# A change to a kernel

A Trainium2 kernel in raw Bass. Each change is traced through the code before it is run; then its result is given, and at the end why.

## The inputs

From the reference program:

~~~python
D_MODEL = 2048
BATCH = 1
SEQ = 512
DEPTH = 1
CHUNK = 64
N_MIXERS = 2
HEAD_DIM = 128
N_HEADS = D_MODEL // HEAD_DIM
Q_BLOCK = 128
POOL_WINDOWS = (2, 4, 8, 16)
N_POOL_GROUPS = len(POOL_WINDOWS)
POOL_GROUP = D_MODEL // N_POOL_GROUPS
D_FF = -(-8 * D_MODEL // (3 * 256)) * 256
N_FOX_LAYERS = (DEPTH + N_MIXERS - 1) // N_MIXERS
N_POOL_LAYERS = DEPTH // N_MIXERS
RMS_EPS = 1e-6
NEG_INF = -1e30
kernel_name = "fox_pool_hybrid_encoder"
_drawn_inputs = setup_inputs
def setup_inputs(seed: int = 0) -> dict:
    key = jax.random.key(seed)
    ks = jax.random.split(key, 13)
    f32 = jnp.float32
    D = D_MODEL
    x = jax.random.normal(ks[0], (BATCH, SEQ, D), f32)
    mix_norm_g = 1.0 + 0.02 * jax.random.normal(ks[1], (DEPTH, D), f32)
    ffn_norm_g = 1.0 + 0.02 * jax.random.normal(ks[2], (DEPTH, D), f32)
    fox_w_in = jax.random.normal(ks[3], (N_FOX_LAYERS, D, 3 * D + N_HEADS), f32) * D ** -0.5
    fox_b_f = 2.0 + 0.5 * jax.random.normal(ks[4], (N_FOX_LAYERS, N_HEADS), f32)
    fox_q_norm_g = 1.0 + 0.02 * jax.random.normal(ks[5], (N_FOX_LAYERS, HEAD_DIM), f32)
    fox_k_norm_g = 1.0 + 0.02 * jax.random.normal(ks[6], (N_FOX_LAYERS, HEAD_DIM), f32)
    fox_w_out = jax.random.normal(ks[7], (N_FOX_LAYERS, D, D), f32) * D ** -0.5
    pool_w = jax.random.normal(ks[8], (N_POOL_LAYERS, N_POOL_GROUPS, POOL_GROUP, POOL_GROUP), f32) * POOL_GROUP ** -0.5
    pool_b = 0.01 * jax.random.normal(ks[9], (N_POOL_LAYERS, D), f32)
    pool_scale = 1.0 + 0.02 * jax.random.normal(ks[10], (N_POOL_LAYERS, D), f32)
    ffn_w_gate_up = jax.random.normal(ks[11], (DEPTH, D, 2 * D_FF), f32) * D ** -0.5
    ffn_w_down = jax.random.normal(ks[12], (DEPTH, D_FF, D), f32) * D_FF ** -0.5
    return {"x": x, "mix_norm_g": mix_norm_g, "ffn_norm_g": ffn_norm_g,
            "fox_w_in": fox_w_in, "fox_b_f": fox_b_f, "fox_q_norm_g": fox_q_norm_g,
            "fox_k_norm_g": fox_k_norm_g, "fox_w_out": fox_w_out,
            "pool_w": pool_w, "pool_b": pool_b, "pool_scale": pool_scale,
            "ffn_w_gate_up": ffn_w_gate_up, "ffn_w_down": ffn_w_down}
def setup_inputs(seed=0):
    import zlib
    import numpy as np
    out = dict(_drawn_inputs(seed))
    spreads = {}
    factors = {'mix_norm_g': 4.2, 'ffn_norm_g': 4.006, 'fox_q_norm_g': 7.391, 'fox_k_norm_g': 8.0}
    for name, (base, spread) in spreads.items():
        noise = np.random.default_rng([zlib.crc32(name.encode()), seed]).standard_normal(out[name].shape)
        drawn = base * np.exp(spread * noise) if base else spread * noise
        out[name] = __import__('jax').numpy.asarray(drawn.astype(out[name].dtype))
    for name, factor in factors.items():
        out[name] = (out[name] * factor).astype(out[name].dtype)
    return out
~~~

## The kernel

This version passes the check below. Parts that the changes do not touch are left out, as marked.

~~~python
from contextlib import ExitStack
import numpy as np
import concourse.bass as bass
from concourse import mybir
P = 128
F32 = mybir.dt.float32
F32R = mybir.dt.float32r
ALU = mybir.AluOpType
ACT = mybir.ActivationFunctionType
AX = mybir.AxisListType
EPS = 1e-6
NEG_INF = -1e30
BIG = 3.0e38
def encoder_layer(nc, x, mix_g, ffn_g, w_in, b_f, g_q, g_k, w_out, w_gu, w_down, y):
    S, D = x.shape
    NH = b_f.shape[1]
    HD = g_q.shape[1]
    FF = w_down.shape[0]
    NT = S // P
    KU = 4
    KG = D // (KU * P)
    NK = D // P
    CW = 512
    HW = S // 2
    ND = D // CW
    NP = FF // CW
    QKV = 3 * HD
    assert NT == 4 and KG == 4 and ND == 4 and HD == P and S == CW and NH == 16 and FF % CW == 0
    U_OUT = KG * NH
    U_FFN = U_OUT + KG * ND
    B_OUT, B_FFN = 4 * NH, 4 * NH + 4 * ND
    OFF = [0, 128, 384, 768]
    SW = 1280
    NSTEP = FF // (2 * P)
    BLOCKS = [8, 7, 7]
    FIRST = [0, 8, 15]
    R_DOWN = NP
    NR = NP + 2 * len(BLOCKS)
    ROUND_K = [8] * NP + [k for k in BLOCKS for _ in range(2)]
    BASE = [sum(2 * k for k in ROUND_K[:r]) for r in range(NR + 1)]
    UNITS = [(r, g, j) for r in range(NR) for g in range(2) for j in range(ROUND_K[r])]
    NU = len(UNITS)
    LANDED, HI_COUNT, T_COUNT = [], [], []
# ... lines 44 to 50 left out
        HI_COUNT.append(his)
    A11, A12, S4, S2, S1, S3, A22, A21 = range(8)
    dram_c = nc.dram_tensor("c_scratch", (NH, S), F32, kind="Internal").ap()
    dram_forms = nc.dram_tensor("forms_scratch", (NSTEP, P, 2, 7, HW), F32, kind="Internal").ap()
    dram_x1 = nc.dram_tensor("x1_scratch", (ND, P, NT, CW), F32, kind="Internal").ap()
    ctx = ExitStack()
    with ctx:
        def at(name, offset, shape, dt=F32):
            return nc.alloc_sbuf_tensor_at(name, shape, dt, offset=offset)
        def sem(name):
            return ctx.enter_context(nc.semaphore(name))
        AREA_A = 16512
        AREA_W = AREA_A + 8 * 14336
        AREA_S = AREA_W + 57344
        AREA_C = AREA_S + 32768
        a_form = at("a_form", AREA_A, [P, 8, 2, 7, HW], F32R)
        work_r = at("work_r", AREA_A, [P, 11 * 512], F32R)
        qT_hi, kT_hi = work_r[:, 0:512], work_r[:, 512:1024]
        qT_lo, kT_lo = work_r[:, 1024:1536], work_r[:, 1536:2048]
        v_hi = work_r[:, 2048:2560].rearrange("p (t c) -> p t c", t=NT)
# ... lines 71 to 95 left out
        fa_x = at("fa_x", AREA_W + 32768 + 16384, [P, 8, HW])
        rows = at("rows", AREA_S, [P, ND, NT, CW])
        fa_a = at("fa_a", AREA_S, [P, 8, HW])
        fa_a_lo = at("fa_a_lo", AREA_S, [P, 8, HW], F32R)
        c_one = at("c_one", AREA_S, [P, 2, CW])
        u_two = at("u_two", AREA_S + 4096, [P, 2, CW])
        fa_b = at("fa_b", AREA_S + 8192, [P, 8, HW])
        fa_b_lo = at("fa_b_lo", AREA_S + 8192, [P, 8, HW], F32R)
        c_neg = at("c_neg", AREA_S + 8192, [P, 2, CW])
        h_top = at("h_top", AREA_S + 16384, [P, 2, CW])
        h_bot = at("h_bot", AREA_S + 20480, [P, 2, CW])
        hs_hi = at("hs_hi", AREA_S + 24576, [P, 7, HW], F32R)
        place = [AREA_C]
        def small(name, shape, dt=F32):
            n = 4
            for s in shape[1:]:
                n *= s
            offset = place[0]
            place[0] += -(-n // 32) * 32
            assert place[0] <= 229344
            return at(name, offset, shape, dt)
# ... lines 117 to 137 left out
        def a_hi(k):
            return act_t[:, k // KU, 0, k % KU, :]
        def a_lo(k):
            return act_t[:, k // KU, 1, k % KU, :]
        G = [ctx.enter_context(nc.psum_tensor(f"gemm{i}", [P, CW], F32)) for i in range(4)]
        X = [ctx.enter_context(nc.psum_tensor(f"aux{i}", [P, CW], F32)) for i in range(4)]
        bank_a, bank_b, bank_c, bank_d = X[0:2], G[0:2], G[2:4], X[2:4]
# ... lines 145 to 174 left out
        x1_stored = [sem(f"x1_stored{d}") for d in range(ND)]
# ... lines 176 to 184 left out
        p6_read, p5_read, p7_read, p4_read = (sem("p6_read"), sem("p5_read"),
                                              sem("p7_read"), sem("p4_read"))
        c22_done, c12_done = sem("c22_done"), sem("c12_done")
        silu_top, silu_bot, hidden_done = sem("silu_top"), sem("silu_bot"), sem("hidden_done")
        hidden_tr, hidden_read = sem("hidden_tr"), sem("hidden_read")
        hs_hi_done, hs_lo_done = sem("hs_hi_done"), sem("hs_lo_done")
        hs_hi_stored, hs_lo_stored = sem("hs_hi_stored"), sem("hs_lo_stored")
        first_ld = [sem(f"first_forms_loaded{j}") for j in range(8)]
        second_ld = [sem(f"second_forms_loaded{j}") for j in range(8)]
        base_done = sem("base_done")
        x1_p12, x4_p1, x2_p5, x4_p7 = sem("x1_p12"), sem("x4_p1"), sem("x2_p5"), sem("x4_p7")
        c_out = sem("c_out")
        f32 = lambda ap: ap.bitcast(F32)
        x_cols = x.rearrange("(t p) (d c) -> d p t c", p=P, c=CW)
        y_cols = y.rearrange("(t p) (d c) -> d p t c", p=P, c=CW)
        rows_flat = rows[:].rearrange("p d t c -> p (d t c)")
        def landed(pair, j, in_proj):
            n = pair + j // 2 + 1
            return 48 * n if in_proj else 16 * n + 32 * (U_OUT // 2)
        def fixed(n):
            return isinstance(n, int)
        def wait_product(engine, r, second, nth):
            last = 7 if second else 5
            if nth == last:
                engine.wait_ge(unit_done, BASE[r] + ROUND_K[r] * (2 if second else 1))
            else:
                engine.wait_ge(product_done, 12 * r + (5 if second else 0) + nth + 1)
        block = ctx.enter_context(nc.Block())
        @block.sync
        def _(sp):
            def load(pair, j, dst, src):
                if not (fixed(pair) and 2 * pair + j < 2):
                    sp.wait_ge(w_lo_done, 2 * (2 * pair + j - 1))
                sp.dma_start(dst, src).then_inc(w_ld[j % 2], 16)
            w_in_v = w_in[:, 0:3 * D].rearrange("(g k p) (s c) -> g p k s c", k=KU, p=P, c=D)
            w_out_v = w_out.rearrange("(g k p) (d c) -> d g p k c", k=KU, p=P, c=CW)
            def load_in(h, kg):
                for s in range(3):
                    load(2 * h, kg, w_raw[:, kg % 2, :, s * HD:(s + 1) * HD],
                         w_in_v[kg, :, :, s, bass.ts(h, HD)])
            def load_c(h):
                if not (fixed(h) and h == 0):
                    sp.wait_ge(bias_done, h)
                sp.dma_start(c_key[:], dram_c[bass.ds(h, 1), :].broadcast_to((P, S)))\
                    .then_inc(ckey_ld, 16)
# ... lines 230 to 250 left out
            def store_x1(d):
                sp.wait_ge(bank_free, B_OUT + NT * (d + 1))
                sp.dma_start(dram_x1[d], rows[:, d]).then_inc(x1_stored[d], 16)
# ... lines 254 to 262 left out
            w_down_v = w_down.rearrange("(g r i p) (c x) -> g i p r c x", r=2, i=2, p=P, c=2)
            def load_forms(b, g, j):
                step = FIRST[b] + j
                sp.wait_ge(hs_hi_stored, 16 * (step + 1))
                sp.wait_ge(hs_lo_stored, 16 * (step + 1))
                if g == 0:
                    sp.dma_start(f32(a_form[:, j, :, 0:3]), dram_forms[step][:, :, 0:3])\
                        .then_inc(first_ld[j], 16)
                else:
                    sp.dma_start(f32(a_form[:, j, :, 3:7]), dram_forms[step][:, :, 3:7])\
                        .then_inc(second_ld[j], 16)
            for n in range(NU):
                r, g, j = UNITS[n]
                s = n % 4
# ... lines 277 to 293 left out
                            .then_inc(f_ld[s], 16)
                if n == 3:
                    store_x1(ND - 1)
                if n >= 4:
                    r0, g0, j0 = UNITS[n - 4]
                    b = (r0 - R_DOWN) // 2 + 1
                    if (r0 == R_DOWN - 1 or r0 > R_DOWN and (r0 - R_DOWN) % 2 == 1) \
                            and b < len(BLOCKS) and j0 < BLOCKS[b]:
                        load_forms(b, g0, j0)
                if n == BASE[R_DOWN] + 8:
                    sp.wait_ge(hidden_tr, 4 * NP)
                    sp.dma_start(rows[:, 2], dram_x1[2]).then_inc(x1_ld[2], 16)
                if n == BASE[R_DOWN] + 9:
                    sp.wait_ge(hs_lo_stored, 16 * (NSTEP - 1))
                    sp.dma_start(rows[:, 0], dram_x1[0]).then_inc(x1_ld[0], 16)
                if n == BASE[R_DOWN] + 18:
                    sp.wait_ge(hs_lo_stored, 16 * NSTEP)
                    sp.dma_start(rows[:, 1], dram_x1[1]).then_inc(x1_ld[1], 16)
                    sp.wait_ge(hs_hi_stored, 16 * NSTEP)
                    sp.dma_start(rows[:, 3], dram_x1[3]).then_inc(x1_ld[3], 16)
            for n in range(2):
                r = NR - 2 + n
                sp.wait_ge(x1_p12, r - R_DOWN + 1)
                sp.dma_start(y_cols[n][:, 0:2], rows[:, n, 0:2]).then_inc(y_stored, 16)
                sp.wait_ge(p5_read, 2 * r + 2)
                sp.dma_start(y_cols[2 + n][:, 2:4], rows[:, 2 + n, 2:4]).then_inc(y_stored, 16)
                sp.wait_ge(c_out, 4 * n + 2)
                sp.dma_start(y_cols[2 + n][:, 0:2], rows[:, 2 + n, 0:2]).then_inc(y_stored, 16)
                for t in range(2):
                    sp.wait_ge(c_out, 4 * n + 3 + t)
                    sp.dma_start(y_cols[n][:, 2 + t], rows[:, n, 2 + t]).then_inc(y_stored, 16)
            sp.wait_ge(y_stored, 16 * 2 * 5)
        def on_its_own(engine):
            engine.sem_inc(waited, 1)
# ... lines 328 to 410 left out
        def _(pe):
            mm = nc.tensor.matmul
            def three(out, a_hi, a_lo, b_hi, b_lo, first, last):
                mm(out, a_hi, b_hi, start=first, stop=False)
                mm(out, a_hi, b_lo, start=False, stop=False)
                return mm(out, a_lo, b_hi, start=False, stop=last)
            def wait_unit(pair, j):
                pe.wait_ge(w_lo_done, 2 * (2 * pair + j) + 2)
# ... lines 419 to 470 left out
            ATTN = {0: [("qk", 0), ("qk", 1)], 1: [("qk", 2)], 2: [("qk", 3)], 4: [("scores",)],
                    9: [("prob",)], 11: [("v",)]}
            ATTN_SECOND = {0: [("qk", 0)], 1: [("qk", 1)], 2: [("qk", 2)], 3: [("qk", 3)],
                           5: [("scores",)], 10: [("prob",)], 12: [("v",)]}
            ATTN_LAST = {0: [("qk", 0), ("qk", 1)], 1: [("qk", 2)], 2: [("qk", 3)], 3: [("scores",)],
# ... lines 476 to 520 left out
            def x_split(kg):
                return lambda k: pe.wait_ge(tr_lo, KU * kg + k + 1)
# ... lines 523 to 536 left out
            def keep_warm(n):
                for _ in range(n):
                    mm(G[1][:], causal_r[:, 0:P], causal_r[:], start=True, stop=True)
# ... lines 540 to 578 left out
            def product(n, form, weights, banks, wait_free, last):
                r, g, j = UNITS[n]
                hi, lo = f_hi[:, n % 3, weights], f_lo[:, n % 4, weights]
                for t in range(2):
                    if j == 0:
                        wait_free(r, t)
                    st_hi = a_form[:, j, 0, form, bass.ts(t, P)]
                    st_lo = a_form[:, j, 1, form, bass.ts(t, P)]
                    mm(banks[t][:], st_hi, hi, start=j == 0, stop=False)
                    mm(banks[t][:], st_hi, lo, start=False, stop=False)
                    i = mm(banks[t][:], st_lo, hi, start=False, stop=j == ROUND_K[r] - 1)
                    if last and t == 1:
                        i.then_inc(unit_done, 1)
                    elif j == ROUND_K[r] - 1:
                        i.then_inc(product_done, 1)
            def free_p1(r, t):
                if r > 0:
                    pe.wait_ge(p6_read, 2 * (r - 1) + t + 1)
            def free_p2(r, t):
                if r > 0:
                    pe.wait_ge(p7_read, 2 * (r - 1) + t + 1)
                else:
                    pe.wait_ge(bank_free, B_FFN)
            def free_p3(r, t):
                if r > 0:
                    pe.wait_ge(p4_read, 2 * (r - 1) + t + 1)
# ... lines 605 to 611 left out
            def free_p6(r, t):
                pe.wait_ge(p1_read, 2 * r + t + 1)
            def free_p7(r, t):
                pe.wait_ge(p2_read, 2 * r + t + 1)
            def free_p4(r, t):
                pe.wait_ge(p3_read, 2 * r + t + 1)
# ... lines 618 to 628 left out
            for n in range(NU):
# ... lines 630 to 632 left out
                if r == 0 and g == 0:
                    pe.wait_ge(aform_lo, j + 1)
                if r >= R_DOWN and (r - R_DOWN) % 2 == 0:
                    pe.wait_ge((second_ld if g else first_ld)[j], 16 * (b + 1))
                if g == 0:
                    product(n, A11, 0, bank_a, free_p1, False)
                    product(n, A12, 1, bank_b, free_p2, False)
# ... lines 640 to 654 left out
        def _(act):
# ... lines 656 to 674 left out
            def transposed_hi(n, kg, i):
                act.wait_ge(tr_done, n + KU * kg + i + 1)
                a.activation(a_hi(KU * kg + i), X[i][:], ACT.Copy,
                             scale=gain[:, n + KU * kg + i:n + KU * kg + i + 1]).then_inc(tr_hi, 1)
            def x_squares(d, t):
                if t == 0:
                    act.wait_ge(x_ld[d], 16)
                squares(NT * d + t, d, t)
            def x1_squares(d, t):
                act.wait_ge(bank_free, B_OUT + NT * d + t + 1)
                squares(NT * ND + NT * d + t, d, t)
            def squares(n, d, t):
                if n >= 2:
                    act.wait_ge(ssx_done, n - 1)
                a.activation(junk_act[:, n % 2], rows[:, d, t, :], ACT.Square, accum_out=ss_x[:, t, d:d + 1])\
                    .then_inc(ssx_done, 1)
            def evac(h, t):
                act.wait_ge(slot_done, 4 * (KG * h + KG - 1) + t + 1)
                a.activation(v_hi[:, t], G[t][:, 2 * HD:QKV], ACT.Copy, scale=rms_x[:, t:t + 1])
                a.activation(qk_raw[:, t, :], G[t][:, 0:2 * HD], ACT.Copy).then_inc(evac_act, 1)
            def qk_split(h):
                act.wait_ge(qk_tr, h + 1)
                a.activation(qT_hi, X[0][:], ACT.Copy, scale=gain_q[:]).then_inc(qk_hi, 1)
                a.activation(kT_hi, X[1][:], ACT.Copy, scale=gain[:, 2 * NK + 1:2 * NK + 2])\
                    .then_inc(qk_hi, 1)
# ... lines 700 to 705 left out
            def prob_split(h):
                for n, (bank, o, w) in enumerate(((X[1], 0, 512), (X[2], 512, 384), (X[3], 896, 384))):
                    act.wait_ge(pT_done, 3 * h + n + 1)
                    a.activation(pT_hi[:, o:o + w], bank[:, 0:w], ACT.Copy).then_inc(pT_hi_done, 1)
            def out_read(h):
                act.wait_ge(o_done, h + 1)
                a.activation(rows_flat[:, bass.ts(h, S)], X[0][:], ACT.Copy).then_inc(o_read, 1)
# ... lines 713 to 818 left out
            def weights_hi(n):
                r, g, j = UNITS[n]
                if n < 2:
                    act.wait_ge(slot_done, 4 * (U_OUT + 15 + n))
                elif n == 2:
                    act.wait_ge(aform_lo, 6)
                else:
                    act.wait_ge(unit_done, n - 2)
                if g == 0:
                    act.wait_ge(f_ld[n % 4], LANDED[n])
                    a.activation(f_hi[:, n % 3, 0:3], f_raw[:, n % 4, 0:3], ACT.Copy).then_inc(f_hi_done, 1)
                else:
                    act.wait_ge(t_step, 3 * T_COUNT[n] + 1)
                    a.activation(f_hi[:, n % 3, 0:2], f_raw[:, n % 4, 0:2], ACT.Copy).then_inc(f_hi_done, 1)
            def weights_hi_rest(n):
                act.wait_ge(t_step, 3 * T_COUNT[n] + 3)
                a.activation(f_hi[:, n % 3, 2:4], f_raw[:, n % 4, 2:4], ACT.Copy).then_inc(f_hi_done, 1)
            def read_p1(r):
                dst = u_two if r < R_DOWN else junk_act
                if r == 0:
                    act.wait_ge(x1_stored[0], 16)
                    act.wait_ge(aform_lo, 7)
                elif r < R_DOWN:
                    act.wait_ge(hs_lo_stored, 16 * (2 * r - 1))
                elif r > R_DOWN:
                    act.wait_ge(x4_p1, r - R_DOWN)
                for t in range(2):
                    wait_product(act, r, False, t)
                    a.activation(dst[:, t], bank_a[t][:], ACT.Copy).then_inc(p1_read, 1)
            def read_p3(r):
                if r == 0:
# ... lines 850 to 853 left out
            def gate_top(r):
                if r == 0:
                    act.wait_ge(rms2_done, 1)
                for t in range(2):
                    act.wait_ge(p2_read, 2 * r + t + 1)
                    a.activation(c_one[:, t], c_one[:, t], ACT.Silu, scale=rms_x[:, t:t + 1])\
                        .then_inc(silu_top, 1)
            def gate_bot(r):
                for t in range(2):
                    act.wait_ge(p4_read, 2 * r + t + 1)
                    a.activation(u_two[:, t], u_two[:, t], ACT.Silu, scale=rms_x[:, 2 + t:3 + t])\
                        .then_inc(silu_bot, 1)
            def hidden_forms(r, i):
                fa = (fa_a, fa_b)[i]
                for half, pair in ((0, slice(0, 8, 7)), (1, slice(1, 7, 5))):
                    act.wait_ge(hidden_tr, 4 * (r - 1) + 2 * i + half + 1)
                    a.activation(fa[:, pair], bank_d[half][:].rearrange("p (b c) -> p b c", b=2), ACT.Copy)\
                        .then_inc(hidden_read, 1)
            def hidden_hi(r, i):
                step = 2 * (r - 1) + i
                act.wait_ge(form_done, 8 + step + 1)
                if step == 0:
                    act.wait_ge(x1_stored[3], 16)
                else:
                    act.wait_ge(hs_hi_stored, 16 * step)
                    act.wait_ge(hs_lo_done, step)
                a.activation(hs_hi[:], (fa_a, fa_b)[i][:, 0:7], ACT.Copy).then_inc(hs_hi_done, 1)
            def store_hi(r, i):
                step = 2 * (r - 1) + i
                act.wait_ge(hs_hi_done, step + 1)
                act.dma_start(dram_forms[step][:, 0], f32(hs_hi[:])).then_inc(hs_hi_stored, 16)
            def store_lo(r, i):
                step = 2 * (r - 1) + i
                act.wait_ge(hs_lo_done, step + 1)
                act.dma_start(dram_forms[step][:, 1], f32((fa_a_lo, fa_b_lo)[i][:, 0:7]))\
                    .then_inc(hs_lo_stored, 16)
            x1_squares(ND - 1, 3)
            weights_hi(0)
            weights_hi(1)
            for n in range(NU):
# ... lines 894 to 896 left out
                if g == 0:
                    if j == 0 and hidden:
                        gate_bot(r - 1)
                    if j == 5 and hidden:
                        store_hi(r, 0)
                else:
                    if j == 1 and hidden:
                        store_hi(r, 1)
                if n + 2 < NU:
                    weights_hi(n + 2)
                if g == 0 and last:
# ... lines 908 to 912 left out
                if g == 0:
# ... lines 914 to 920 left out
                    if j == 3 and hidden:
                        hidden_forms(r, 0)
                    if j == 4 and hidden:
                        hidden_hi(r, 0)
                        hidden_forms(r, 1)
                    if j == 5 and hidden:
                        store_lo(r, 0)
                    if j == 6 and hidden:
                        hidden_hi(r, 1)
                else:
                    if j == 2 and r < R_DOWN:
                        gate_top(r)
                    if j == 5 and hidden:
                        store_lo(r, 1)
        @block.vector
        def _(dve):
            v = nc.vector
# ... lines 938 to 947 left out
            def scaled_lo(out, src, scale, hi):
                return v.scalar_tensor_tensor(out, src, scale, f32(hi), ALU.mult, ALU.subtract)
# ... lines 950 to 954 left out
            def row_sums(n):
                dve.wait_ge(ssx_done, NT * ND * (n + 1))
                v.tensor_reduce(ss_sum[:], ss_x[:], AX.X, ALU.add).then_inc(sum_done, 1)
# ... lines 958 to 1080 left out
            def block_sums(nth, fa):
                v.tensor_tensor(fa[:, S1], fa[:, A21], fa[:, A22], ALU.subtract).then_inc(form_step, 1)
                v.tensor_tensor(fa[:, S3], fa[:, A11], fa[:, A21], ALU.subtract).then_inc(form_step, 1)
                dve.wait_ge(form_step, 3 * nth + 1)
                v.tensor_tensor(fa[:, S2], fa[:, S1], fa[:, A11], ALU.subtract).then_inc(form_step, 1)
                dve.wait_ge(form_step, 3 * nth + 3)
                v.tensor_tensor(fa[:, S4], fa[:, A12], fa[:, S2], ALU.add).then_inc(form_done, 1)
            def form_sums(q, fa):
                dve.wait_ge(xform_read, 2 * q + 2)
                block_sums(q, fa)
            def form_lo(q, fa):
                dve.wait_ge(aform_hi, q + 1)
                v.tensor_tensor(a_form[:, q, 1], fa[:, 0:7], f32(a_form[:, q, 0]), ALU.subtract)\
                    .then_inc(aform_lo, 1)
            def x1_add(d, t):
                if t == 0:
                    dve.wait_ge(x_ld[d], 32)
                dve.wait_ge(slot_done, 4 * (U_OUT + KG * d + KG - 1) + t + 1)
                v.tensor_tensor(rows[:, d, t, :], G[t][:], rows[:, d, t, :], ALU.add).then_inc(bank_free, 1)
# ... lines 1100 to 1134 left out
            def weights_lo(n):
                g = UNITS[n][1]
                dve.wait_ge(f_hi_done, HI_COUNT[n])
                v.tensor_tensor(f_lo[:, n % 4, 0:3 + g], f_raw[:, n % 4, 0:3 + g],
                                f32(f_hi[:, n % 3, 0:3 + g]), ALU.subtract).then_inc(f_lo_done, 1)
            def sums_t1_t3(n):
                dve.wait_ge(f_ld[n % 4], LANDED[n])
                f = f_raw[:, n % 4]
                v.tensor_tensor(f[:, 0:2], f[:, 0:2], f[:, 1:4:2], ALU.add).then_inc(t_step, 1)
            def sums_t2_t4(n):
                f = f_raw[:, n % 4]
                dve.wait_ge(t_step, 3 * T_COUNT[n] + 1)
                v.tensor_tensor(f[:, 3], f[:, 0], f[:, 3], ALU.add).then_inc(t_step, 1)
                dve.wait_ge(t_step, 3 * T_COUNT[n] + 2)
                v.tensor_tensor(f[:, 2], f[:, 3], f[:, 2], ALU.add).then_inc(t_step, 1)
            def read_p2(r):
                for t in range(2):
                    dve.wait_ge(p1_read, 2 * r + t + 1)
                    wait_product(dve, r, False, 2 + t)
                    v.tensor_tensor(c_one[:, t], bank_b[t][:], u_two[:, t], ALU.add).then_inc(p2_read, 1)
            def second_pass_read(r):
                if r == 0:
                    dve.wait_ge(x1_stored[2], 16)
                else:
                    dve.wait_ge(hs_lo_stored, 16 * 2 * r)
                for t in range(2):
                    wait_product(dve, r, True, t)
                    v.tensor_tensor(u_two[:, t], bank_a[t][:], u_two[:, t], ALU.add).then_inc(p6_read, 1)
                for t in range(2):
                    dve.wait_ge(p6_read, 2 * r + t + 1)
                    wait_product(dve, r, True, 2 + t)
                    v.tensor_tensor(h_bot[:, t], bank_d[t][:], u_two[:, t], ALU.subtract).then_inc(p5_read, 1)
                for t in range(2):
                    dve.wait_ge(p5_read, 2 * r + t + 1)
                    wait_product(dve, r, True, 4 + t)
                    v.tensor_tensor(c_neg[:, t], bank_b[t][:], h_bot[:, t], ALU.subtract).then_inc(c22_done, 1)
                    v.tensor_tensor(u_two[:, t], bank_b[t][:], u_two[:, t], ALU.add).then_inc(p7_read, 1)
                for t in range(2):
                    dve.wait_ge(p7_read, 2 * r + t + 1)
                    wait_product(dve, r, True, 6 + t)
                    v.tensor_tensor(u_two[:, t], bank_c[t][:], u_two[:, t], ALU.add).then_inc(p4_read, 1)
# ... lines 1176 to 1186 left out
            def hidden_bot(r):
                for t in range(2):
                    dve.wait_ge(c22_done, 2 * r + t + 1)
                    dve.wait_ge(silu_bot, 2 * r + t + 1)
                    v.scalar_tensor_tensor(h_bot[:, t], c_neg[:, t], rms_neg[:, 2 + t:3 + t], u_two[:, t],
                                           ALU.mult, ALU.mult).then_inc(hidden_done, 1)
            def hidden_sums(r, i):
                step = 2 * (r - 1) + i
                dve.wait_ge(hidden_read, 2 * step + 2)
                block_sums(8 + step, (fa_a, fa_b)[i])
            def hidden_lo(r, i, forms, signals):
                dve.wait_ge(hs_hi_done, 2 * (r - 1) + i + 1)
                out, src = ((fa_a_lo, fa_a), (fa_b_lo, fa_b))[i]
                last = v.tensor_tensor(out[:, forms], src[:, forms], f32(hs_hi[:, forms]), ALU.subtract)
                if signals:
                    last.then_inc(hs_lo_done, 1)
            def add_p2_p3(r):
                n = (r - R_DOWN) % 2
                if r < R_DOWN + 2:
                    dve.wait_ge(x1_ld[n], 16)
                for t in range(2):
                    wait_product(dve, r, False, 2 + t)
                    v.tensor_tensor(rows[:, n, t], bank_b[t][:], rows[:, n, t], ALU.add).then_inc(p2_read, 1)
                if r < R_DOWN + 2:
                    dve.wait_ge(base_done, 2 * n + 2)
                for t in range(2):
                    wait_product(dve, r, False, 4 + t)
                    v.tensor_tensor(rows[:, 2 + n, t], bank_c[t][:], rows[:, 2 + n, t], ALU.add)\
                        .then_inc(p3_read, 1)
            def add_p1(r):
                n = (r - R_DOWN) % 2
                dve.wait_ge(p1_read, 2 * r + 2)
                dve.wait_ge(p2_read, 2 * r + 2)
                x1, x4 = rows[:, n, 0:2], rows[:, 2 + n, 2:4]
                v.tensor_tensor(x1, x1, junk_act[:], ALU.add).then_inc(x1_p12, 1)
                v.tensor_tensor(x4, junk_act[:], x4, ALU.subtract).then_inc(x4_p1, 1)
            def down_read(r):
                n = (r - R_DOWN) % 2
                dve.wait_ge(x4_p1, r - R_DOWN + 1)
                for t in range(2):
                    wait_product(dve, r, True, t)
                    x4 = rows[:, 2 + n, 2 + t]
                    v.tensor_tensor(x4, bank_a[t][:], x4, ALU.add).then_inc(p6_read, 1)
                for t in range(2):
                    wait_product(dve, r, True, 2 + t)
                    x2 = rows[:, n, 2 + t]
                    v.tensor_tensor(x2, bank_d[t][:], x2, ALU.add).then_inc(x2_p5, 1)
                for t in range(2):
                    dve.wait_ge(p6_read, 2 * r + t + 1)
                    wait_product(dve, r, True, 4 + t)
                    x4, x3 = rows[:, 2 + n, 2 + t], rows[:, 2 + n, t]
                    v.tensor_tensor(x4, bank_b[t][:], x4, ALU.add).then_inc(x4_p7, 1)
                    v.tensor_tensor(x3, bank_b[t][:], x3, ALU.add).then_inc(p7_read, 1)
            def add_p4(r):
                n = (r - R_DOWN) % 2
                for t in range(2):
                    dve.wait_ge(x2_p5, 2 * (r - R_DOWN) + t + (1 if r < NR - 1 else 3))
                    wait_product(dve, r, True, 6 + t)
                    x2 = rows[:, n, 2 + t]
                    i = v.tensor_tensor(x2, bank_c[t][:], x2, ALU.add)
                    if r < NR - 1:
                        i.then_inc(p4_read, 1)
                    else:
                        i.then_inc(c_out, 1)
            def finish_x4(r):
                n = (r - R_DOWN) % 2
                for t in range(2):
                    dve.wait_ge(x4_p7, 2 * (r - R_DOWN) + t + 1)
                    x4 = rows[:, 2 + n, 2 + t]
                    v.tensor_tensor(x4, bank_d[t][:], x4, ALU.subtract).then_inc(p5_read, 1)
            def last_sums(r):
                n = (r - R_DOWN) % 2
                for t in range(2):
                    dve.wait_ge(p5_read, 2 * r + t + 1)
                    dve.wait_ge(p7_read, 2 * r + t + 1)
                    x3, x4 = rows[:, 2 + n, t], rows[:, 2 + n, 2 + t]
                    v.tensor_tensor(x3, x3, x4, ALU.add).then_inc(c_out, 1)
            def last_bottom(r):
                n = (r - R_DOWN) % 2
                for t in range(2):
                    x2, x4 = rows[:, n, 2 + t], rows[:, 2 + n, 2 + t]
                    if r < NR - 1:
                        dve.wait_ge(p4_read, 2 * r + t + 1)
                        v.tensor_tensor(x2, x2, x4, ALU.subtract).then_inc(c_out, 1)
                    else:
                        dve.wait_ge(x2_p5, 2 * (r - R_DOWN) + t + 1)
                        v.tensor_tensor(x2, x2, x4, ALU.subtract).then_inc(x2_p5, 1)
            x1_add(ND - 1, 3)
            weights_lo(0)
            for n in range(NU):
                r, g, j = UNITS[n]
                hidden = 1 <= r <= R_DOWN
                last = j == ROUND_K[r] - 1
                sums = n + 2 < NU and UNITS[n + 2][1] == 1
                if sums:
                    sums_t1_t3(n + 2)
                if n + 1 < NU:
                    weights_lo(n + 1)
                if sums:
                    sums_t2_t4(n + 2)
                if g == 0:
                    if r == 0:
# ... lines 1289 to 1296 left out
                    if hidden:
# ... lines 1298 to 1302 left out
                            hidden_bot(r - 1)
                        if j == 3:
                            hidden_sums(r, 0)
                        if j == 4:
                            hidden_lo(r, 0, slice(0, 7), True)
                        if j == 5:
                            hidden_sums(r, 1)
                    if r > R_DOWN:
                        if j == 0:
                            finish_x4(r - 1)
                        if r == NR - 1 and j == 1:
                            last_sums(r - 1)
                        if r == NR - 1 and j == 2:
# ... lines 1316 to 1319 left out
                        else:
                            add_p2_p3(r)
                else:
                    if r >= R_DOWN and j == 1:
                        add_p1(r)
                    if hidden and j == 3:
                        hidden_lo(r, 1, slice(0, 3), False)
                    if hidden and j == 4:
                        hidden_lo(r, 1, slice(3, 7), True)
                    if last and r < R_DOWN:
                        second_pass_read(r)
                    if last and r >= R_DOWN:
                        down_read(r)
                        if r < NR - 1:
                            add_p4(r)
                        else:
                            finish_x4(r)
                            last_sums(r)
                            last_bottom(r)
                            add_p4(r)
_INS = ["x", "mix_norm_g", "ffn_norm_g", "fox_w_in", "fox_b_f", "fox_q_norm_g", "fox_k_norm_g",
        "fox_w_out", "ffn_w_gate_up", "ffn_w_down"]
def kernel(**inputs):
    import concourse.bacc as _bacc
    from concourse.bass_utils import run_bass_kernel_spmd as _run
    nc = _bacc.Bacc("TRN2", target_bir_lowering=False, num_devices=1)
    arrays, aps = {}, {}
    for name in _INS:
        a = np.ascontiguousarray(inputs[name])
        if a.ndim == 3:
            a = a[0]
        arrays[f"in_{name}"] = a
        aps[name] = nc.dram_tensor(f"in_{name}", a.shape, mybir.dt.from_np(a.dtype),
                                   kind="ExternalInput").ap()
    shape = arrays["in_x"].shape
    y = nc.dram_tensor("out_y", shape, F32, kind="ExternalOutput").ap()
    encoder_layer(nc, *[aps[n] for n in _INS], y)
    r = _run(nc, [arrays], core_ids=[0])
    return r.results[0]["out_y"].reshape(inputs["x"].shape)
~~~

## The check

Each version is built for the chip and then run in the instruction-level simulator with its race detector on. The run must end, and the outputs must be finite and agree with the reference within bounds. A version can fail by a data race, a semaphore race, a deadlock, NaN or inf, wrong values, a read of memory that it has not written, or a refusal by the build. The simulator fills memory that was never written with NaN and refuses most reads of bytes that still belong to an earlier tile.

## Change 1, to the kernel above

~~~diff
--- before.py
+++ after.py
@@ -51,7 +51,7 @@
         HI_COUNT.append(his)
     A11, A12, S4, S2, S1, S3, A22, A21 = range(8)
     dram_c = nc.dram_tensor("c_scratch", (NH, S), F32, kind="Internal").ap()
-    dram_forms = nc.dram_tensor("forms_scratch", (NSTEP, P, 2, 7, HW), F32, kind="Internal").ap()
+    dram_forms = nc.dram_tensor("forms_scratch", (NSTEP, P, 7, HW), F32, kind="Internal").ap()
     dram_x1 = nc.dram_tensor("x1_scratch", (ND, P, NT, CW), F32, kind="Internal").ap()
     ctx = ExitStack()
     with ctx:
@@ -64,6 +64,7 @@
         AREA_S = AREA_W + 57344
         AREA_C = AREA_S + 32768
         a_form = at("a_form", AREA_A, [P, 8, 2, 7, HW], F32R)
+        a_raw = [at(f"a_raw{j}", AREA_A + 14336 * j + 7168, [P, 7, HW]) for j in range(8)]
         work_r = at("work_r", AREA_A, [P, 11 * 512], F32R)
         qT_hi, kT_hi = work_r[:, 0:512], work_r[:, 512:1024]
         qT_lo, kT_lo = work_r[:, 1024:1536], work_r[:, 1536:2048]
@@ -96,15 +97,12 @@
         fa_x = at("fa_x", AREA_W + 32768 + 16384, [P, 8, HW])
         rows = at("rows", AREA_S, [P, ND, NT, CW])
         fa_a = at("fa_a", AREA_S, [P, 8, HW])
-        fa_a_lo = at("fa_a_lo", AREA_S, [P, 8, HW], F32R)
         c_one = at("c_one", AREA_S, [P, 2, CW])
         u_two = at("u_two", AREA_S + 4096, [P, 2, CW])
         fa_b = at("fa_b", AREA_S + 8192, [P, 8, HW])
-        fa_b_lo = at("fa_b_lo", AREA_S + 8192, [P, 8, HW], F32R)
-        c_neg = at("c_neg", AREA_S + 8192, [P, 2, CW])
+        c_neg = at("c_neg", AREA_S + 24576, [P, 2, CW])
         h_top = at("h_top", AREA_S + 16384, [P, 2, CW])
         h_bot = at("h_bot", AREA_S + 20480, [P, 2, CW])
-        hs_hi = at("hs_hi", AREA_S + 24576, [P, 7, HW], F32R)
         place = [AREA_C]
         def small(name, shape, dt=F32):
             n = 4
@@ -187,13 +185,13 @@
         c22_done, c12_done = sem("c22_done"), sem("c12_done")
         silu_top, silu_bot, hidden_done = sem("silu_top"), sem("silu_bot"), sem("hidden_done")
         hidden_tr, hidden_read = sem("hidden_tr"), sem("hidden_read")
-        hs_hi_done, hs_lo_done = sem("hs_hi_done"), sem("hs_lo_done")
-        hs_hi_stored, hs_lo_stored = sem("hs_hi_stored"), sem("hs_lo_stored")
+        forms_stored = [sem("forms_stored0"), sem("forms_stored1")]
         first_ld = [sem(f"first_forms_loaded{j}") for j in range(8)]
         second_ld = [sem(f"second_forms_loaded{j}") for j in range(8)]
+        down_hi, down_lo = sem("down_hi"), sem("down_lo")
         base_done = sem("base_done")
         x1_p12, x4_p1, x2_p5, x4_p7 = sem("x1_p12"), sem("x4_p1"), sem("x2_p5"), sem("x4_p7")
-        c_out = sem("c_out")
+        c_out, x2_x4 = sem("c_out"), sem("x2_x4")
         f32 = lambda ap: ap.bitcast(F32)
         x_cols = x.rearrange("(t p) (d c) -> d p t c", p=P, c=CW)
         y_cols = y.rearrange("(t p) (d c) -> d p t c", p=P, c=CW)
@@ -209,6 +207,16 @@
                 engine.wait_ge(unit_done, BASE[r] + ROUND_K[r] * (2 if second else 1))
             else:
                 engine.wait_ge(product_done, 12 * r + (5 if second else 0) + nth + 1)
+        LOAD_AT, LOAD_NTH = {}, {}
+        for b in range(len(BLOCKS)):
+            r = R_DOWN - 1 + 2 * b
+            second = BASE[r] + ROUND_K[r]
+            for j in range(BLOCKS[b]):
+                LOAD_AT[BASE[r] + 2 * j] = (b, 0, j)
+                LOAD_AT[second + 1 - ROUND_K[r] % 2 + 2 * j] = (b, 1, j)
+        assert len(LOAD_AT) == 2 * NSTEP
+        for n in sorted(LOAD_AT):
+            LOAD_NTH[LOAD_AT[n]] = len(LOAD_NTH)
         block = ctx.enter_context(nc.Block())
         @block.sync
         def _(sp):
@@ -263,14 +271,11 @@
             w_down_v = w_down.rearrange("(g r i p) (c x) -> g i p r c x", r=2, i=2, p=P, c=2)
             def load_forms(b, g, j):
                 step = FIRST[b] + j
-                sp.wait_ge(hs_hi_stored, 16 * (step + 1))
-                sp.wait_ge(hs_lo_stored, 16 * (step + 1))
+                sp.wait_ge(forms_stored[step % 2], 16 * (step // 2 + 1))
                 if g == 0:
-                    sp.dma_start(f32(a_form[:, j, :, 0:3]), dram_forms[step][:, :, 0:3])\
-                        .then_inc(first_ld[j], 16)
+                    sp.dma_start(a_raw[j][:, 0:3], dram_forms[step][:, 0:3]).then_inc(first_ld[j], 16)
                 else:
-                    sp.dma_start(f32(a_form[:, j, :, 3:7]), dram_forms[step][:, :, 3:7])\
-                        .then_inc(second_ld[j], 16)
+                    sp.dma_start(a_raw[j][:, 3:7], dram_forms[step][:, 3:7]).then_inc(second_ld[j], 16)
             for n in range(NU):
                 r, g, j = UNITS[n]
                 s = n % 4
@@ -294,22 +299,19 @@
                             .then_inc(f_ld[s], 16)
                 if n == 3:
                     store_x1(ND - 1)
-                if n >= 4:
-                    r0, g0, j0 = UNITS[n - 4]
-                    b = (r0 - R_DOWN) // 2 + 1
-                    if (r0 == R_DOWN - 1 or r0 > R_DOWN and (r0 - R_DOWN) % 2 == 1) \
-                            and b < len(BLOCKS) and j0 < BLOCKS[b]:
-                        load_forms(b, g0, j0)
+                if n - 4 in LOAD_AT:
+                    load_forms(*LOAD_AT[n - 4])
                 if n == BASE[R_DOWN] + 8:
+                    for d in range(ND):
+                        sp.wait_ge(x1_stored[d], 16)
                     sp.wait_ge(hidden_tr, 4 * NP)
                     sp.dma_start(rows[:, 2], dram_x1[2]).then_inc(x1_ld[2], 16)
                 if n == BASE[R_DOWN] + 9:
-                    sp.wait_ge(hs_lo_stored, 16 * (NSTEP - 1))
+                    sp.wait_ge(forms_stored[0], 16 * NP)
                     sp.dma_start(rows[:, 0], dram_x1[0]).then_inc(x1_ld[0], 16)
                 if n == BASE[R_DOWN] + 18:
-                    sp.wait_ge(hs_lo_stored, 16 * NSTEP)
+                    sp.wait_ge(forms_stored[1], 16 * NP)
                     sp.dma_start(rows[:, 1], dram_x1[1]).then_inc(x1_ld[1], 16)
-                    sp.wait_ge(hs_hi_stored, 16 * NSTEP)
                     sp.dma_start(rows[:, 3], dram_x1[3]).then_inc(x1_ld[3], 16)
             for n in range(2):
                 r = NR - 2 + n
@@ -317,10 +319,13 @@
                 sp.dma_start(y_cols[n][:, 0:2], rows[:, n, 0:2]).then_inc(y_stored, 16)
                 sp.wait_ge(p5_read, 2 * r + 2)
                 sp.dma_start(y_cols[2 + n][:, 2:4], rows[:, 2 + n, 2:4]).then_inc(y_stored, 16)
-                sp.wait_ge(c_out, 4 * n + 2)
+                sp.wait_ge(c_out, 2 * n + 2)
                 sp.dma_start(y_cols[2 + n][:, 0:2], rows[:, 2 + n, 0:2]).then_inc(y_stored, 16)
                 for t in range(2):
-                    sp.wait_ge(c_out, 4 * n + 3 + t)
+                    if n == 0:
+                        sp.wait_ge(x2_x4, t + 1)
+                    else:
+                        sp.wait_ge(c_out, 5 + t)
                     sp.dma_start(y_cols[n][:, 2 + t], rows[:, n, 2 + t]).then_inc(y_stored, 16)
             sp.wait_ge(y_stored, 16 * 2 * 5)
         def on_its_own(engine):
@@ -633,7 +638,7 @@
                 if r == 0 and g == 0:
                     pe.wait_ge(aform_lo, j + 1)
                 if r >= R_DOWN and (r - R_DOWN) % 2 == 0:
-                    pe.wait_ge((second_ld if g else first_ld)[j], 16 * (b + 1))
+                    pe.wait_ge(down_lo, LOAD_NTH[b, g, j] + 1)
                 if g == 0:
                     product(n, A11, 0, bank_a, free_p1, False)
                     product(n, A12, 1, bank_b, free_p2, False)
@@ -839,7 +844,7 @@
                     act.wait_ge(x1_stored[0], 16)
                     act.wait_ge(aform_lo, 7)
                 elif r < R_DOWN:
-                    act.wait_ge(hs_lo_stored, 16 * (2 * r - 1))
+                    act.wait_ge(forms_stored[0], 16 * r)
                 elif r > R_DOWN:
                     act.wait_ge(x4_p1, r - R_DOWN)
                 for t in range(2):
@@ -865,28 +870,20 @@
                         .then_inc(silu_bot, 1)
             def hidden_forms(r, i):
                 fa = (fa_a, fa_b)[i]
+                if i == 1 and r > 1:
+                    act.wait_ge(forms_stored[1], 16 * (r - 1))
                 for half, pair in ((0, slice(0, 8, 7)), (1, slice(1, 7, 5))):
                     act.wait_ge(hidden_tr, 4 * (r - 1) + 2 * i + half + 1)
                     a.activation(fa[:, pair], bank_d[half][:].rearrange("p (b c) -> p b c", b=2), ACT.Copy)\
                         .then_inc(hidden_read, 1)
-            def hidden_hi(r, i):
+            def store_forms(r, i):
                 step = 2 * (r - 1) + i
                 act.wait_ge(form_done, 8 + step + 1)
-                if step == 0:
-                    act.wait_ge(x1_stored[3], 16)
-                else:
-                    act.wait_ge(hs_hi_stored, 16 * step)
-                    act.wait_ge(hs_lo_done, step)
-                a.activation(hs_hi[:], (fa_a, fa_b)[i][:, 0:7], ACT.Copy).then_inc(hs_hi_done, 1)
-            def store_hi(r, i):
-                step = 2 * (r - 1) + i
-                act.wait_ge(hs_hi_done, step + 1)
-                act.dma_start(dram_forms[step][:, 0], f32(hs_hi[:])).then_inc(hs_hi_stored, 16)
-            def store_lo(r, i):
-                step = 2 * (r - 1) + i
-                act.wait_ge(hs_lo_done, step + 1)
-                act.dma_start(dram_forms[step][:, 1], f32((fa_a_lo, fa_b_lo)[i][:, 0:7]))\
-                    .then_inc(hs_lo_stored, 16)
+                act.dma_start(dram_forms[step], (fa_a, fa_b)[i][:, 0:7]).then_inc(forms_stored[i], 16)
+            def down_forms_hi(b, g, j):
+                act.wait_ge((second_ld if g else first_ld)[j], 16 * (b + 1))
+                forms = slice(3, 7) if g else slice(0, 3)
+                a.activation(a_form[:, j, 0, forms], a_raw[j][:, forms], ACT.Copy).then_inc(down_hi, 1)
             x1_squares(ND - 1, 3)
             weights_hi(0)
             weights_hi(1)
@@ -897,11 +894,6 @@
                 if g == 0:
                     if j == 0 and hidden:
                         gate_bot(r - 1)
-                    if j == 5 and hidden:
-                        store_hi(r, 0)
-                else:
-                    if j == 1 and hidden:
-                        store_hi(r, 1)
                 if n + 2 < NU:
                     weights_hi(n + 2)
                 if g == 0 and last:
@@ -921,17 +913,16 @@
                     if j == 3 and hidden:
                         hidden_forms(r, 0)
                     if j == 4 and hidden:
-                        hidden_hi(r, 0)
                         hidden_forms(r, 1)
-                    if j == 5 and hidden:
-                        store_lo(r, 0)
+                    if j == 4 and hidden:
+                        store_forms(r, 0)
                     if j == 6 and hidden:
-                        hidden_hi(r, 1)
+                        store_forms(r, 1)
                 else:
                     if j == 2 and r < R_DOWN:
                         gate_top(r)
-                    if j == 5 and hidden:
-                        store_lo(r, 1)
+                if n - 3 in LOAD_AT:
+                    down_forms_hi(*LOAD_AT[n - 3])
         @block.vector
         def _(dve):
             v = nc.vector
@@ -1155,8 +1146,7 @@
             def second_pass_read(r):
                 if r == 0:
                     dve.wait_ge(x1_stored[2], 16)
-                else:
-                    dve.wait_ge(hs_lo_stored, 16 * 2 * r)
+                    dve.wait_ge(x1_stored[3], 16)
                 for t in range(2):
                     wait_product(dve, r, True, t)
                     v.tensor_tensor(u_two[:, t], bank_a[t][:], u_two[:, t], ALU.add).then_inc(p6_read, 1)
@@ -1194,12 +1184,11 @@
                 step = 2 * (r - 1) + i
                 dve.wait_ge(hidden_read, 2 * step + 2)
                 block_sums(8 + step, (fa_a, fa_b)[i])
-            def hidden_lo(r, i, forms, signals):
-                dve.wait_ge(hs_hi_done, 2 * (r - 1) + i + 1)
-                out, src = ((fa_a_lo, fa_a), (fa_b_lo, fa_b))[i]
-                last = v.tensor_tensor(out[:, forms], src[:, forms], f32(hs_hi[:, forms]), ALU.subtract)
-                if signals:
-                    last.then_inc(hs_lo_done, 1)
+            def down_forms_lo(b, g, j):
+                dve.wait_ge(down_hi, LOAD_NTH[b, g, j] + 1)
+                forms = slice(3, 7) if g else slice(0, 3)
+                v.tensor_tensor(a_form[:, j, 1, forms], a_raw[j][:, forms], f32(a_form[:, j, 0, forms]),
+                                ALU.subtract).then_inc(down_lo, 1)
             def add_p2_p3(r):
                 n = (r - R_DOWN) % 2
                 if r < R_DOWN + 2:
@@ -1228,10 +1217,6 @@
                     x4 = rows[:, 2 + n, 2 + t]
                     v.tensor_tensor(x4, bank_a[t][:], x4, ALU.add).then_inc(p6_read, 1)
                 for t in range(2):
-                    wait_product(dve, r, True, 2 + t)
-                    x2 = rows[:, n, 2 + t]
-                    v.tensor_tensor(x2, bank_d[t][:], x2, ALU.add).then_inc(x2_p5, 1)
-                for t in range(2):
                     dve.wait_ge(p6_read, 2 * r + t + 1)
                     wait_product(dve, r, True, 4 + t)
                     x4, x3 = rows[:, 2 + n, 2 + t], rows[:, 2 + n, t]
@@ -1240,14 +1225,24 @@
             def add_p4(r):
                 n = (r - R_DOWN) % 2
                 for t in range(2):
-                    dve.wait_ge(x2_p5, 2 * (r - R_DOWN) + t + (1 if r < NR - 1 else 3))
                     wait_product(dve, r, True, 6 + t)
                     x2 = rows[:, n, 2 + t]
-                    i = v.tensor_tensor(x2, bank_c[t][:], x2, ALU.add)
+                    v.tensor_tensor(x2, bank_c[t][:], x2, ALU.add).then_inc(p4_read, 1)
+            def add_p5(r):
+                n = (r - R_DOWN) % 2
+                for t in range(2):
                     if r < NR - 1:
-                        i.then_inc(p4_read, 1)
-                    else:
-                        i.then_inc(c_out, 1)
+                        dve.wait_ge(p4_read, 2 * r + t + 1)
+                    wait_product(dve, r, True, 2 + t)
+                    x2 = rows[:, n, 2 + t]
+                    v.tensor_tensor(x2, bank_d[t][:], x2, ALU.add).then_inc(x2_p5, 1)
+            def add_last_p4(r):
+                n = (r - R_DOWN) % 2
+                for t in range(2):
+                    dve.wait_ge(x2_x4, 2 + t + 1)
+                    wait_product(dve, r, True, 6 + t)
+                    x2 = rows[:, n, 2 + t]
+                    v.tensor_tensor(x2, bank_c[t][:], x2, ALU.add).then_inc(c_out, 1)
             def finish_x4(r):
                 n = (r - R_DOWN) % 2
                 for t in range(2):
@@ -1264,13 +1259,9 @@
             def last_bottom(r):
                 n = (r - R_DOWN) % 2
                 for t in range(2):
+                    dve.wait_ge(x2_p5, 2 * (r - R_DOWN) + t + 1)
                     x2, x4 = rows[:, n, 2 + t], rows[:, 2 + n, 2 + t]
-                    if r < NR - 1:
-                        dve.wait_ge(p4_read, 2 * r + t + 1)
-                        v.tensor_tensor(x2, x2, x4, ALU.subtract).then_inc(c_out, 1)
-                    else:
-                        dve.wait_ge(x2_p5, 2 * (r - R_DOWN) + t + 1)
-                        v.tensor_tensor(x2, x2, x4, ALU.subtract).then_inc(x2_p5, 1)
+                    v.tensor_tensor(x2, x2, x4, ALU.subtract).then_inc(x2_x4, 1)
             x1_add(ND - 1, 3)
             weights_lo(0)
             for n in range(NU):
@@ -1278,10 +1269,13 @@
                 hidden = 1 <= r <= R_DOWN
                 last = j == ROUND_K[r] - 1
                 sums = n + 2 < NU and UNITS[n + 2][1] == 1
-                if sums:
+                meeting = (g == 0 and j == ROUND_K[r] - 2) or (g == 1 and j == 0)
+                if sums and not meeting:
                     sums_t1_t3(n + 2)
                 if n + 1 < NU:
                     weights_lo(n + 1)
+                if sums and meeting:
+                    sums_t1_t3(n + 2)
                 if sums:
                     sums_t2_t4(n + 2)
                 if g == 0:
@@ -1303,12 +1297,11 @@
                             hidden_bot(r - 1)
                         if j == 3:
                             hidden_sums(r, 0)
-                        if j == 4:
-                            hidden_lo(r, 0, slice(0, 7), True)
                         if j == 5:
                             hidden_sums(r, 1)
                     if r > R_DOWN:
                         if j == 0:
+                            add_p5(r - 1)
                             finish_x4(r - 1)
                         if r == NR - 1 and j == 1:
                             last_sums(r - 1)
@@ -1320,12 +1313,8 @@
                         else:
                             add_p2_p3(r)
                 else:
-                    if r >= R_DOWN and j == 1:
+                    if r >= R_DOWN and j == 4:
                         add_p1(r)
-                    if hidden and j == 3:
-                        hidden_lo(r, 1, slice(0, 3), False)
-                    if hidden and j == 4:
-                        hidden_lo(r, 1, slice(3, 7), True)
                     if last and r < R_DOWN:
                         second_pass_read(r)
                     if last and r >= R_DOWN:
@@ -1333,10 +1322,13 @@
                         if r < NR - 1:
                             add_p4(r)
                         else:
+                            add_p5(r)
                             finish_x4(r)
                             last_sums(r)
                             last_bottom(r)
-                            add_p4(r)
+                            add_last_p4(r)
+                if n - 4 in LOAD_AT:
+                    down_forms_lo(*LOAD_AT[n - 4])
 _INS = ["x", "mix_norm_g", "ffn_norm_g", "fox_w_in", "fox_b_f", "fox_q_norm_g", "fox_k_norm_g",
         "fox_w_out", "ffn_w_gate_up", "ffn_w_down"]
 def kernel(**inputs):
~~~

### Trace

**Step 1. The diff in order.**
- `dram_forms` loses its hi/lo axis.
- `a_raw[j]` is a new F32 view at `AREA_A + 14336*j + 7168`.
- `fa_a_lo`, `fa_b_lo` and `hs_hi` go; `c_neg` moves to `AREA_S + 24576`.
- Four `hs_*` semaphores become `forms_stored[0..1]`; `down_hi`, `down_lo` and `x2_x4` are new.
- Tables `LOAD_AT` and `LOAD_NTH` are new.
- SP: `load_forms` moves raw forms at new units; `x1` reload waits and final store waits change.
- PE waits on `down_lo`. `read_p1` waits on `forms_stored[0]`.
- ACT: `hidden_forms` gains a wait; `store_forms` and `down_forms_hi` are new.
- DVE: `second_pass_read` waits change; `down_forms_lo`, `add_p5` and `add_last_p4` are new; `down_read`, `add_p4` and `last_bottom` are recut; `sums_t1_t3` is reordered at `meeting`; `add_p1` moves to `j == 4`.

**Step 2. Constants.** FF = 5632, so NP = R_DOWN = 11, NSTEP = 22, NR = 17. BASE[10..17] = 160, 176, 192, 208, 222, 236, 250, 264.

**Step 3. `LOAD_AT`.** Block 0 (r=10): first forms at 160..174 even, second at 169..183 odd. Block 1 (r=12): 192..204 even, 201..213 odd. Block 2 (r=14, K=7): 222..234 even, 229..241 odd. No key collides: 16+14+14 = 44 = 2*NSTEP, so the assert holds. ACT and DVE both walk the keys in ascending order, so `LOAD_NTH + 1` is the right count on `down_hi` and `down_lo`.

**Step 4. Are the forms free when reloaded?** First forms j are last read in unit BASE[r]+j, and the key is BASE[r]+2j. Second forms are last read in 168+j against 169+2j, in 200+j against 201+2j, and in 229+j against 229+2j. The key never precedes the last reader. SP loads at n = key+4. Its per-unit wait (lines 277 to 293) is left out; the old code loaded the forms of `UNITS[n - 4]` at the same point, so that unseen wait must already order unit n-4's PE reads. ACT's hi write then follows through `first_ld`/`second_ld`.

**Step 5. Do forms arrive before use, without a cycle?** ACT splits at key+3, DVE at key+4. Unit 183 (11,0,7) needs key 174, DVE iteration 178. Unit 191 needs key 183, iteration 187. Unit 214 needs key 204, iteration 208; 221 needs 213, iteration 217; 242 needs 234, iteration 238; 249 needs 241, iteration 245. While ACT waits at key+3, weights up to key+5 have been issued, and SP needs only the units up to the key. SP's extra waits at n=184 and 185 need `hidden_tr` of round 11 and `forms_stored[0]` 176, the latter issued by ACT at n=180. At 185 the form load precedes the wait. No cycle appears.

**Step 6. In-place lo.** `a_form` holds 14336 bytes per j, with lo at +7168, exactly `a_raw[j]`. `down_forms_lo` reads and writes the same elements at the same index. Two tensor sources exclude the 2-port modes, as the Trainium skill's VectorE page states, so the split-half overlap hazard does not arise. ACT writes hi and DVE writes lo as F32R in SBUF. The slices 0:3 and 3:7 are disjoint, so loading one half does not touch the other being read.

**Step 7. Stores of forms.** Step = 2(r-1)+i, so `forms_stored[step % 2] >= 16*(step // 2 + 1)` names round r. `store_forms` waits `form_done` 8+step+1; the final sum came after `form_step` 3*nth+3, covering S1, S3 and S2, and `hidden_read` covers the ACT-written blocks. Can two DMAs on one semaphore overlap? `read_p1(r)` waits 16*r before store r+1 of i=0; `hidden_forms(r,1)` waits 16*(r-1) before store r of i=1. The skill's warning about shared in-flight DMA semaphores is met.

**Step 8. Reuse of fa_a and fa_b.** `u_two` is next written by `read_p1(r)` after 16*r; `c_one` is written after `p1_read`. `fa_b` is next written by `hidden_forms(r+1,1)` after its new wait. In round 1 `fa_b` lies over rows[1]; the line waiting for `x1_stored[1]` is not printed, but old `c_neg` wrote the first half of those bytes already in round 0, earlier than this, so that ordering likely carries forward.

**Step 9. `c_neg` at rows[3].** The first write is in `second_pass_read(0)`, which now waits `x1_stored[3]`. h_bot ends at 24576, where c_neg starts; it ends at 28672. Its last read, `hidden_bot(10)`, precedes `hidden_tr` 44, which SP awaits before reloading rows[3]. Dropping `hs_lo_stored` from this function leaves only u_two's overlap with fa_a, closed in step 8.

**Step 10. Reloads.** rows[0] waits `forms_stored[0]` 176 and rows[1] waits `forms_stored[1]` 176, each 11 stores. All dram_x1 writes are awaited at n=184.

**Step 11. P5 moved.** For r<16, `add_p4` adds P4 and increments `p4_read`; `add_p5(r)` at (r+1,0,0) waits it and reads bank_d before `finish_x4` raises `p5_read`. `free_p5` is left out, but that semaphore still comes after both reads in DVE order. Could `add_p4(13)` read x2 before `add_p5(11)` has landed? `finish_x4(11)` follows `add_p5(11)` in the FIFO, and its `p5_read` feeds PE's next P5, whose later products `add_p4(13)` awaits. `add_p1` at j=4 still precedes `down_read`, even with K=7, and `read_p1(r+1)` comes in the next round.

**Step 12. Tail counts.** `x2_p5` reaches 12 over six rounds; `last_bottom(15)` waits 9 and 10, `last_bottom(16)` 11 and 12. `x2_x4` reaches 2, then 4; `add_last_p4` waits 3 and 4. `c_out` goes 2, 4, 5, 6, matching SP's waits 2, 4, 5, 6. The n=0 bottom stores use `x2_x4` 1 and 2. `y_stored` still gets ten DMAs. x4 is final before `last_bottom`, because `last_sums` waited `p5_read`. The call of `last_bottom(15)` lies in left-out lines.

**Step 13. `meeting`.** At (g=0, j=K-2), `weights_lo(n+1)` needs only a first-half hi. At (g=1, j=0) it needs both hi parts of n+1. A cycle would arise only if ACT issued `weights_hi_rest(n+1)` after `weights_hi(n+2)`, which waits for the moved sum. The call site and most of the HI_COUNT computation are left out. Printed ACT code issues `weights_hi(n + 2)` in iteration n, and `sums_t2_t4(n+2)` feeds the rest in the same iteration; nothing printed shows a cycle. `t_step` counts are unchanged.

**Step 14. Weighing.** One net extra semaphore is added; the total cannot be formed from the print. The riskiest new access is the raw DMA over the lo forms, ordered by `if n - 4 in LOAD_AT` after the unit's completion and by PE's `down_lo` wait. The unseen placement of the rest split is the main remaining doubt. The forecast is that the version passes.

Verdict before the run: it passes the check (chance of passing: 82 in 100).

### Result

The version passed the check. It also gave the right result on a Trainium2 chip.

## Why change 1 passed

A near version failed with a semaphore race:

~~~text
SemaphoreRace: Activation (I-10317) waits for semaphore $199 forms_stored >= 16, which can be met by Activation (I-10302) (incremented it to 16) and also by Activation (I-10312) (incremented it to 32): on hardware the wait may pass after either.
~~~

From that version to this one:

~~~diff
--- before.py
+++ after.py
@@ -186,5 +186,5 @@
         silu_top, silu_bot, hidden_done = sem("silu_top"), sem("silu_bot"), sem("hidden_done")
         hidden_tr, hidden_read = sem("hidden_tr"), sem("hidden_read")
-        forms_stored = sem("forms_stored")
+        forms_stored = [sem("forms_stored0"), sem("forms_stored1")]
         first_ld = [sem(f"first_forms_loaded{j}") for j in range(8)]
         second_ld = [sem(f"second_forms_loaded{j}") for j in range(8)]
@@ -272,5 +272,5 @@
             def load_forms(b, g, j):
                 step = FIRST[b] + j
-                sp.wait_ge(forms_stored, 16 * (step + 1))
+                sp.wait_ge(forms_stored[step % 2], 16 * (step // 2 + 1))
                 if g == 0:
                     sp.dma_start(a_raw[j][:, 0:3], dram_forms[step][:, 0:3]).then_inc(first_ld[j], 16)
@@ -308,8 +308,8 @@
                     sp.dma_start(rows[:, 2], dram_x1[2]).then_inc(x1_ld[2], 16)
                 if n == BASE[R_DOWN] + 9:
-                    sp.wait_ge(forms_stored, 16 * (NSTEP - 1))
+                    sp.wait_ge(forms_stored[0], 16 * NP)
                     sp.dma_start(rows[:, 0], dram_x1[0]).then_inc(x1_ld[0], 16)
                 if n == BASE[R_DOWN] + 18:
-                    sp.wait_ge(forms_stored, 16 * NSTEP)
+                    sp.wait_ge(forms_stored[1], 16 * NP)
                     sp.dma_start(rows[:, 1], dram_x1[1]).then_inc(x1_ld[1], 16)
                     sp.dma_start(rows[:, 3], dram_x1[3]).then_inc(x1_ld[3], 16)
@@ -845,5 +845,5 @@
                     act.wait_ge(aform_lo, 7)
                 elif r < R_DOWN:
-                    act.wait_ge(forms_stored, 16 * (2 * r - 1))
+                    act.wait_ge(forms_stored[0], 16 * r)
                 elif r > R_DOWN:
                     act.wait_ge(x4_p1, r - R_DOWN)
@@ -872,5 +872,5 @@
                 fa = (fa_a, fa_b)[i]
                 if i == 1 and r > 1:
-                    act.wait_ge(forms_stored, 16 * 2 * (r - 1))
+                    act.wait_ge(forms_stored[1], 16 * (r - 1))
                 for half, pair in ((0, slice(0, 8, 7)), (1, slice(1, 7, 5))):
                     act.wait_ge(hidden_tr, 4 * (r - 1) + 2 * i + half + 1)
@@ -880,5 +880,5 @@
                 step = 2 * (r - 1) + i
                 act.wait_ge(form_done, 8 + step + 1)
-                act.dma_start(dram_forms[step], (fa_a, fa_b)[i][:, 0:7]).then_inc(forms_stored, 16)
+                act.dma_start(dram_forms[step], (fa_a, fa_b)[i][:, 0:7]).then_inc(forms_stored[i], 16)
             def down_forms_hi(b, g, j):
                 act.wait_ge((second_ld if g else first_ld)[j], 16 * (b + 1))
~~~

The tightest place is reuse of `fa_a`. `read_p1(r)` writes `u_two`, which shares bytes with `fa_a`, after both form stores of round r were issued.

In the near version both stores incremented one `forms_stored`. `read_p1(1)` waited for `16 * (2 * r - 1)`, that is 16, while the second store, of `fa_b`, could also be in flight. The message names an Activation wait for 16 that I-10302 or I-10312 can meet. The counts 16 and 32 make these the stores of steps 0 and 1, and the only Activation wait for 16 is the one in `read_p1(1)`.

Here `.then_inc(forms_stored[i], 16)` gives each buffer its own count, and `act.wait_ge(forms_stored[0], 16 * r)` can be met only by stores of `fa_a`. The ACT queue issues the next such store after that wait. `act.wait_ge(forms_stored[1], 16 * (r - 1))` likewise stands before the next `fa_b` store. So each semaphore has one DMA in flight.

The message gives the ambiguity rule. The Trainium skill's DMA page gives the hardware ground: completion is not FIFO, and increments of two DMAs sharing a semaphore can fill one count. The near version on a chip: not run.

The trace in hindsight. The forecast was right. Step 7 decided it: it asked "can two DMAs on one semaphore overlap?" and closed it with the two waits that the near version's run bears on. Recounted: `BASE[17]` 264, 44 loads, `forms_stored` 176 each, `x2_p5` 12, `x2_x4` 4, `c_out` 6, one net semaphore.

Steps 4, 8, 11, 12 and 13 rested partly on left-out lines: SP's per-unit wait, the wait on `x1_stored[1]`, `free_p5`, the call of `last_bottom(15)`, and the `weights_hi_rest` call with `HI_COUNT`. The pass settles for the simulator that these raise no race or deadlock and that the semaphores fit. The chip run separately gave the right result.

To carry over. When a change merges or splits DMA completion semaphores, check at each wait whether another DMA on the same semaphore, one that the wait does not count, may already be in flight without being ordered after the completions that the wait counts; if so, the wait does not show that the earlier transfer finished.
